# A change to a kernel

A Trainium2 kernel in Tile for eight cores. Each change is traced through the code before it is run; then its result is given, and at the end why.

## The inputs

From the reference program:

~~~python
D_MODEL = 2048
BATCH = 1
SEQ = 512
DEPTH = 1
W_CONV = D_MODEL // 2
CONV_GROUPS = 8
W_MLSTM = D_MODEL - W_CONV
N_HEADS_M = 4
HEAD_DIM_M = W_MLSTM // N_HEADS_M
CONV_WIDTH = 3
CHUNK = 64
D_FF = 5632
LN_EPS = 1e-5
HEAD_NORM_EPS = 1e-6
N_IN = 3 * W_CONV + 4 * W_MLSTM + 2 * N_HEADS_M
kernel_name = "hybrid_shortconv_mlstm_convffn_deepnorm"
_drawn_inputs = setup_float32
def setup_float32(seed: int = 0) -> dict:
    key = jax.random.key(0)
    ks = jax.random.split(key, 16)
    beta = (8 * DEPTH) ** -0.25
    nrm = jax.random.normal
    x = nrm(ks[0], (BATCH, SEQ, D_MODEL), jnp.float32)
    col_scale = jnp.ones((N_IN,), jnp.float32)
    col_scale = col_scale.at[2 * W_CONV:3 * W_CONV].set(beta)
    col_scale = col_scale.at[3 * W_CONV + 2 * W_MLSTM:3 * W_CONV + 3 * W_MLSTM].set(beta)
    w_in = nrm(ks[1], (DEPTH, D_MODEL, N_IN), jnp.float32) * (D_MODEL ** -0.5) * col_scale
    b_i = 0.1 * nrm(ks[2], (DEPTH, N_HEADS_M), jnp.float32)
    b_f = jnp.linspace(3.0, 6.0, N_HEADS_M, dtype=jnp.float32) + 0.1 * nrm(ks[3], (DEPTH, N_HEADS_M), jnp.float32)
    b_gates = jnp.concatenate([b_i, b_f], axis=-1)
    w_sc_conv = nrm(ks[4], (DEPTH, CONV_WIDTH, W_CONV), jnp.float32) * (CONV_WIDTH ** -0.5)
    mh_gain = 1.0 + 0.02 * nrm(ks[5], (DEPTH, W_MLSTM), jnp.float32)
    w_out = nrm(ks[6], (DEPTH, D_MODEL, D_MODEL), jnp.float32) * (D_MODEL ** -0.5) * beta
    ln1_g = 1.0 + 0.02 * nrm(ks[7], (DEPTH, D_MODEL), jnp.float32)
    ln1_b = 0.02 * nrm(ks[8], (DEPTH, D_MODEL), jnp.float32)
    w_up = nrm(ks[9], (DEPTH, D_MODEL, 2 * D_FF), jnp.float32) * (D_MODEL ** -0.5)
    w_ffn_conv = nrm(ks[10], (DEPTH, CONV_WIDTH, 2 * D_FF), jnp.float32) * (CONV_WIDTH ** -0.5)
    b_ffn_conv = 0.02 * nrm(ks[11], (DEPTH, 2 * D_FF), jnp.float32)
    w_down = nrm(ks[12], (DEPTH, D_FF, D_MODEL), jnp.float32) * (D_FF ** -0.5) * beta
    ln2_g = 1.0 + 0.02 * nrm(ks[13], (DEPTH, D_MODEL), jnp.float32)
    ln2_b = 0.02 * nrm(ks[14], (DEPTH, D_MODEL), jnp.float32)
    return {"x": x, "w_in": w_in, "b_gates": b_gates, "w_sc_conv": w_sc_conv,
            "mh_gain": mh_gain, "w_out": w_out, "ln1_g": ln1_g, "ln1_b": ln1_b,
            "w_up": w_up, "w_ffn_conv": w_ffn_conv, "b_ffn_conv": b_ffn_conv,
            "w_down": w_down, "ln2_g": ln2_g, "ln2_b": ln2_b}
def setup_float32(seed=0):
    import zlib
    import numpy as np
    out = dict(_drawn_inputs(seed))
    spreads = {}
    factors = {'mh_gain': 21.367,
     'ln1_g': 2.709,
     'ln1_b': 2.721,
     'b_ffn_conv': 6.774,
     'ln2_g': 7.7,
     'ln2_b': 7.74}
    for name, (base, spread) in spreads.items():
        noise = np.random.default_rng([zlib.crc32(name.encode()), seed]).standard_normal(out[name].shape)
        drawn = base * np.exp(spread * noise) if base else spread * noise
        out[name] = __import__('jax').numpy.asarray(drawn.astype(out[name].dtype))
    for name, factor in factors.items():
        out[name] = (out[name] * factor).astype(out[name].dtype)
    return out
def setup_inputs():
    return {k: jnp.asarray(v).astype(jnp.bfloat16) for k, v in setup_float32(0).items()}
~~~

## The kernel

This version passes the check below. Lines that stand in the diff are not repeated here, as marked.

~~~python
from concourse import bass, mybir
from concourse.libnrt import (
    PhysicalAddress,
    TRN2_NUM_CORES_PER_NODE,
    get_dma_mask_from_physical,
    logical_to_physical_core_id,
)
S = 512
D = 2048
FF = 5632
ALPHA = 2.0 ** 0.25
LN_EPS = 1e-5
HN_EPS = 1e-6
GROUPS = [list(range(8))]
# ... lines 15 to 28 stand in the diff
    for lg, p in enumerate(phys):
        q = phys[lg ^ 1]
        out[p] = (q, get_dma_mask_from_physical(p, q))
    return out
def kernel(tc, ins, outs):
    nc = tc.nc
    bf = mybir.dt.bfloat16
    f32 = mybir.dt.float32
    A = mybir.ActivationFunctionType
    M = mybir.AluOpType
    E = mybir.EngineType
    ds = bass.ds
    pid = nc.partition_id()
    x, w_in, w_up, w_dn, w_out = ins["x"], ins["w_in"], ins["w_up"], ins["w_down"], ins["w_out"]
    same = _partners(0) == _partners(1)
    ctxs = []
    def enter(c):
        v = c.__enter__()
        ctxs.append(c)
        return v
    P = enter(tc.sbuf_pool(name="per", bufs=1))
    PS = enter(tc.psum_pool(name="ps", bufs=6))
    PT = enter(tc.psum_pool(name="pt", bufs=2))
    def mm_tile():
        return PS.tile([128, 512], f32, name="mm", tag="mm")
    CA = 256
    wua = P.tile([128, 2, 8, 2, CA], bf, name="wua")
    wub = P.tile([128, 2, 8, 2, 704 - CA], bf, name="wub")
    wuh = P.tile([128, 2, 8, 2, 64], bf, name="wuh")
    zg = [P.tile([128, 8, S], bf, name=f"zg{j}") for j in range(2)]
    prm = P.tile([128, 128], bf, name="prm")
    prb = P.tile([64, 128], bf, name="prb")
    pe_ = P.tile([128, 36], f32, name="pe_")
    pf = P.tile([128, 44], f32, name="pf")
    gb = P.tile([128, 16, 2], bf, name="gb")
    own = P.tile([128, 2, 2], f32, name="own")
    idb = P.tile([128, 128], bf, name="idb")
    idf = P.tile([128, 128], f32, name="idf")
    onesf = P.tile([128, 128], f32, name="onesf")
    triu = P.tile([128, 128], f32, name="triu")
    mhalf = P.tile([128, 4], f32, name="mhalf")
    l2g = P.tile([128, 256], bf, name="l2g")
    l2b = P.tile([128, 256], bf, name="l2b")
    zb = P.tile([128, 2, S], bf, name="zb")
    x1a = P.tile([128, 2, S], bf, name="x1a")
    rbc = P.tile([128, S], f32, name="rbc")
    nbc = P.tile([128, S], f32, name="nbc")
    GB = P.tile([128, 11, 2], f32, name="GB")
    stg = P.tile([128, 8, 8], f32, name="stg")
    junk = P.tile([1, 4], f32, name="junk")
    early_cm = tc.sbuf_pool(name="early", bufs=1)
# ... lines 80 to 102 stand in the diff
                            fill=0.0, base=0, channel_multiplier=-1)
    nc.gpsimd.affine_select(out=triu[:], in_=onesf[:], pattern=[[1, 128]], compare_op=M.is_ge,
                            fill=0.0, base=0, channel_multiplier=-1)
    bgt = P.tile([128, 8], bf, name="bgt")
    bg = P.tile([128, 2], f32, name="bg")
    nc.scalar.dma_start(out=bgt[:], in_=ins["b_gates"][0:1, :].broadcast_to([128, 8]))
    nc.scalar.dma_start(out=prb[0:3, :], in_=ins["w_sc_conv"][0])
# ... lines 110 to 119 stand in the diff
    nc.scalar.activation(junk[:, 0:1], junk[:, 0:1], A.Softplus)
    q = nc.gpsimd
    wfc, bfc = ins["w_ffn_conv"], ins["b_ffn_conv"]
    nc.vector.tensor_copy(idb[:], idf[:])
# ... lines 124 to 182 stand in the diff
    nF = W.tile([128, 4], f32, name="nF", bufs=1)
    dga = W.tile([128, 4, 128], f32, name="dga", bufs=1)
    Mb = W.tile([128, S], f32, name="Mb", bufs=1)
    nc.scalar.activation(sp_[:], gs[:, :, ds(head + 4, 1)].rearrange("p b o -> p (b o)"), A.Softplus, scale=-1.0, bias=bg[:, 1:2])
# ... lines 187 to 197 stand in the diff
        nc.vector.scalar_tensor_tensor(acol[:], gs[:, :, ds(head, 1)].rearrange("p b o -> p (b o)"), bg[:, 0:1], Fp[:],
                                       op0=M.add, op1=M.add)
# ... lines 200 to 206 stand in the diff
            nc.tensor.matmul(abp[:, b * 128:(b + 1) * 128], lhsT=onesf[:], rhs=dga[:, b, :], start=True, stop=True)
        nc.vector.tensor_tensor_scan(Mb[:], abp[:], dga[:].rearrange("p b c -> p (b c)"), 0.0, op0=M.max, op1=M.bypass)
    ptp = PT.tile([128, 36], bf, name="tp", tag="tp")
# ... lines 210 to 219 stand in the diff
        Dm = W.tile([128, n], f32, name=f"Dm{b}", bufs=1)
        nc.scalar.activation(Dm[:, 0:n], Mb[:, b * 128:S], A.Exp, bias=acol[:, b:b + 1], scale=-1.0)
        nc.gpsimd.affine_select(out=Dm[:, 0:128], in_=Dm[:, 0:128], pattern=[[1, 128]], compare_op=M.is_ge,
                                fill=0.0, base=0, channel_multiplier=-1)
        Dms.append(Dm)
    mx = W.tile([128, 4, 128], f32, name="mx", tag="fa", bufs=3)
# ... lines 226 to 285 stand in the diff
            for s in range(b + 1):
                nc.tensor.matmul(npz.rearrange("p (h e) -> p h e", h=2), lhsT=ST[s][:, (b - s) * 128:(b - s + 1) * 128],
                                 rhs=vall[:, :, s, :], start=(s == 0), stop=(s == b))
# ... lines 289 to 299 stand in the diff
    nc.vector.reciprocal(dn_[:, 1], dn_[:, 0])
    nc.vector.tensor_tensor(dn_[:, 2], mv[:, :, 1], dn_[:, 1], op=M.mult)
    nc.vector.tensor_tensor(dn_[:, 2], dn_[:, 2], dn_[:, 1], op=M.mult)
    nc.vector.tensor_scalar(dn_[:, 2], dn_[:, 2], HN_EPS, None, op0=M.add)
    nc.gpsimd.tensor_tensor(dn_[:, 3], dn_[:, 2], mhalf[:], op=M.pow)
    nc.vector.tensor_tensor(dn_[:, 3], dn_[:, 3], dn_[:, 1], op=M.mult)
    for b in range(4):
        nc.vector.tensor_scalar(hn[:, b, :], nps[b // 2][:, (b % 2) * 256:(b % 2) * 256 + 128], mv[:, b, 0:1],
                                dn_[:, 3, b:b + 1], op0=M.subtract, op1=M.mult)
    htp = PT.tile([128, S], bf, name="tp", tag="tp")
# ... lines 310 to 317 stand in the diff
        for r in range(8):
            nc.tensor.matmul(zp[j][:], lhsT=wo[:, 8 * half + r, j * 128:(j + 1) * 128], rhs=src[:, r, :],
                             start=(half == 0 and r == 0), stop=(half == 1 and r == 7))
    def w_mm(out, i, j, r, rhs, start, stop):
        if i < 10:
            c = (i // 2) * 128
            w = wua[:, j, r, i % 2, c:c + 128] if c < CA else wub[:, j, r, i % 2, c - CA:c - CA + 128]
            nc.tensor.matmul(out, lhsT=w, rhs=rhs, start=start, stop=stop)
        else:
            nc.tensor.matmul(out, lhsT=wuh[:, j, r].rearrange("p h c -> p (h c)"), rhs=rhs, start=start, stop=stop)
    gbp = PS.tile([128, 11, 2], f32, name="mm", tag="mm")
    gbw = mm_tile()
# ... lines 330 to 336 stand in the diff
    hgs = W.tile([128, S], f32, name="hgs", tag="fa", bufs=3)
# ... lines 338 to 350 stand in the diff
    zs = [W.tile([128, S], bf, name=f"zs{j}", bufs=1) for j in range(2)]
    sq = [W.tile([128, S], bf, name=f"sq{j}", bufs=1) for j in range(2)]
# ... lines 353 to 360 stand in the diff
    load_up(wub, CA, 704 - CA, 1, 1)
    for _ in range(4):
        nc.tensor.matmul(gbw[:], lhsT=wo[:, 0, 0:128], rhs=ycv[:, 0, :], start=True, stop=True)
    for b in range(4):
        for o in range(2):
            for j in range(2):
                src = sq[j][:] if o else zb[:, j, :]
                nc.tensor.matmul(stp[:, b, o:o + 1], lhsT=src[:, b * 128:(b + 1) * 128], rhs=onesb[:],
# ... lines 369 to 376 stand in the diff
    L_cm = tc.sbuf_pool(name="late", bufs=1)
    L = L_cm.__enter__()
    w2_cm = tc.sbuf_pool(name="wk2", bufs=2)
    W = w2_cm.__enter__()
    hg = [L.tile([128, 8, S], bf, name=f"hg{i}") for i in range(5)]
    wd = L.tile([128, 8, 5, 256], bf, name="wd")
    wdh = L.tile([128, 4, 256], bf, name="wdh")
    hh = L.tile([128, 8, S], bf, name="hh")
    st2g = L.tile([128, 4, 8, 6], f32, name="st2g")
    yog = [L.tile([128, 8, 256], bf, name=f"yog{b}") for b in range(4)]
    cc_cm = tc.collective(replica_groups=GROUPS,
                          shared_outs=[t[:] for t in hg] + [hh[0:64], st2g[:]] + [t[:] for t in yog], sems=14)
    wdr = w_dn[0].rearrange("(r f) c -> f r c", r=8)
    for h in range(2):
        nc.sync.dma_start(out=wdh[64 * h:64 * h + 64], in_=wdr[640:704].rearrange("f (r h) c -> f h r c", h=2)[:, h])
    for j in range(5):
        for r in range(0, 8, 4):
            nc.sync.dma_start(out=wd[:, r:r + 4, j, :], in_=wdr[j * 128:(j + 1) * 128, r:r + 4])
    ups = {}
    gq = [(gi, j, r) for gi in (10, 5, 4, 7, 6, 9, 8) for j in range(2) for r in range(8)]
    def up_mm(i, js=(0, 1), ng=0):
        for j in js:
            for r in range(8):
                w_mm(ups[i][:], i, j, r, zg[j][:, r, :], j == 0 and r == 0, j == 1 and r == 7)
# ... lines 401 to 411 stand in the diff
    mu = W.tile([128, 4], f32, name="mu", bufs=1)
    v1 = W.tile([128, 4], f32, name="v1", bufs=1)
    v2 = W.tile([128, 4], f32, name="v2", bufs=1)
    rs = W.tile([128, 4, 2], f32, name="rs", bufs=1)
    nc.vector.tensor_scalar(mu[:], tot[:, :, 0], 1.0 / D, None, op0=M.mult)
    nc.vector.tensor_tensor(v1[:], mu[:], mu[:], op=M.mult)
    nc.vector.scalar_tensor_tensor(v2[:], tot[:, :, 1], 1.0 / D, v1[:], op0=M.mult, op1=M.subtract)
    nc.vector.tensor_scalar(v2[:], v2[:], 0.0, LN_EPS, op0=M.max, op1=M.add)
    nc.gpsimd.tensor_tensor(rs[:, :, 0], v2[:], mhalf[:], op=M.pow)
    nc.vector.scalar_tensor_tensor(rs[:, :, 1], mu[:], -1.0, rs[:, :, 0], op0=M.mult, op1=M.mult)
    dgs = {}
    for o in range(2):
        for b in range(4):
            dg = W.tile([128, 128], f32, name="dg", bufs=8)
            nc.vector.tensor_scalar(dg[:], idf[:], rs[:, b, o:o + 1], None, op0=M.mult)
            dgs[b, o] = dg
    up_mm(1, (1,))
    for o, t in ((0, rbc), (1, nbc)):
        bp = PT.tile([128, S], f32, name="tp", tag="tp")
        for b in range(4):
            nc.tensor.matmul(bp[:, b * 128:(b + 1) * 128], lhsT=onesf[:], rhs=dgs[b, o][:], start=True, stop=True)
        nc.scalar.copy(t[:], bp[:])
    cc = cc_cm.__enter__()
    sems = cc.sems
    ub = [L.tile([128, S + 2], bf, name=f"u{i}") for i in range(3)]
    for u in ub:
        nc.gpsimd.memset(u[:, 0:2], 0.0)
    accs = {}
    nbs = {}
    us = {}
    cnt = [0]
    def tap(i):
        return [pf[:, t * 5 + i // 2 + 15 * (i % 2):][:, 0:1] if i < 10 else pf[:, 30 + t:31 + t] for t in range(3)]
    def nbias(i):
        nb = W.tile([128, S], bf, name="nb", bufs=3)
        nc.gpsimd.tensor_scalar(nb[:], nbc[:], GB[:, i, 0:1], GB[:, i, 1:2], op0=M.mult, op1=M.add)
        nbs[i] = nb
    def s1(i):
        tt = W.tile([128, S], bf, name="tt")
        nc.vector.tensor_tensor(tt[:], ups[i][:], rbc[:], op=M.mult)
        u = ub[cnt[0] % 3]
        cnt[0] += 1
        nc.vector.tensor_tensor(u[:, 2:S + 2], tt[:], nbs[i][:], op=M.add)
        bc = pf[:, 33 + 5 * (i % 2) + i // 2:][:, 0:1] if i < 10 else pf[:, 43:44]
        a0 = W.tile([128, S], bf, name="a0")
        nc.scalar.activation(a0[:], u[:, 2:S + 2], A.Identity, scale=tap(i)[2], bias=bc)
        b1 = W.tile([128, S], bf, name="b1")
        nc.scalar.activation(b1[:], u[:, 1:S + 1], A.Copy, scale=tap(i)[1])
        us[i] = (u, a0, b1)
    def s3(i):
        u, a0, b1 = us[i]
        a1 = W.tile([128, S], bf, name="a1")
        nc.vector.tensor_tensor(a1[:], b1[:], a0[:], op=M.add)
        a2 = W.tile([128, S], bf, name="a2", bufs=4)
        nc.vector.scalar_tensor_tensor(a2[:], u[:, 0:S], tap(i)[0], a1[:], op0=M.mult, op1=M.add)
        accs[i] = a2
    sgs = {}
    def g1(i):
        sg = W.tile([128, S], bf, name="sg")
        if i == 10:
            nc.scalar.activation(sg[0:64, :], accs[10][64:128, :], A.Silu)
        else:
            nc.scalar.activation(sg[:], accs[i][:], A.Silu)
        sgs[i] = sg
    def g2(i):
        h = W.tile([128, S], bf, name="h")
        if i == 10:
            nc.vector.tensor_tensor(h[0:64, :], sgs[i][0:64, :], accs[10][0:64, :], op=M.mult)
            cc.remote_dma_broadcast_einops(hh[0:64], h[0:64, :], remote_sem=sems[5], repeat="R p f -> S p R f")
            cc.wait_inc(sems[5], 16, acquire=[hh[0:64]])
            hv = hh[:].rearrange("p (r h) f -> p h r f", h=2)
            nc.sync.dma_start(out=hv[64:128, 0], in_=hv[0:64, 1])
        else:
            jt = i // 2
            nc.vector.tensor_tensor(h[:], sgs[i][:], accs[i - 1][:], op=M.mult)
            cc.remote_dma_broadcast_einops(hg[jt][:], h[:], remote_sem=sems[jt], repeat="R p f -> S p R f")
            cc.wait_inc(sems[jt], 16, acquire=[hg[jt][:]])
    xt = [W.tile([128, S], f32, name=f"xt{j}", bufs=1) for j in range(2)]
    rq = []
    for j in range(2):
        rq += [lambda j=j: nc.gpsimd.tensor_tensor(xt[j][:], zb[:, j, :], rbc[:], op=M.mult),
               lambda j=j: nc.gpsimd.tensor_tensor(xt[j][:], xt[j][:], nbc[:], op=M.add),
               lambda j=j: nc.gpsimd.tensor_scalar(xt[j][:], xt[j][:], own[:, 0, j:j + 1], own[:, 1, j:j + 1], op0=M.mult, op1=M.add),
               lambda j=j: nc.gpsimd.tensor_scalar(x1a[:, j, :], xt[j][:], ALPHA, None, op0=M.mult)]
    for j in range(2):
        nc.vector.tensor_copy(wuh[:, j], wub[:, j, :, :, 640 - CA:704 - CA])
    seq = (1, 0, 3, 2, 10, 5, 4, 7, 6, 9, 8)
    nbias(1)
    nbias(0)
    def tail_(i):
        s3(i)
        if i % 2 or i == 10:
            g1(i)
        elif i % 2 == 0:
            g2(i + 1)
    for n_, i in enumerate(seq):
        prev = seq[n_ - 1] if n_ else None
        if 0 < n_ < 4:
            up_mm(i, (1,), 5)
            if n_ == 3:
                nc.scalar.copy(GB[:, 4:11, :], gbp[:, 4:11, :])
        elif n_ >= 4:
            ups[i] = mm_tile()
            up_mm(i)
        s1(i)
        for m_ in {2: (), 3: (4, 5)}.get(n_, (n_ + 2,)):
            if m_ < len(seq):
                nbias(seq[m_])
        if prev is not None and prev != 9:
            tail_(prev)
        if prev == 5:
            g2(10)
        for _ in range(2):
            if n_ >= 3 and rq:
                rq.pop(0)()
        if i == 9:
            tail_(9)
    tail_(8)
    dps = [mm_tile() for _ in range(4)]
    def dn_res(b):
        for j in range(2):
            nc.tensor.matmul(dps[b][:, j * 128:(j + 1) * 128], lhsT=x1a[:, j, b * 128:(b + 1) * 128], rhs=idb[:],
                             start=False, stop=False)
    def dn(b, jt, last=False):
        for r in range(8):
            if jt == 5:
                if r % 2 == 0:
                    nc.tensor.matmul(dps[b][:, 0:256], lhsT=hh[:, r, b * 128:(b + 1) * 128], rhs=wdh[:, r // 2, :],
                                     start=False, stop=False)
            else:
                nc.tensor.matmul(dps[b][:, 0:256], lhsT=hg[jt][:, r, b * 128:(b + 1) * 128], rhs=wd[:, r, jt, :],
                                 start=(jt == 0 and r == 0), stop=(last and r == 7))
    def fin_a(b):
        bs = W.tile([128, 6], f32, name="bs2")
        nc.vector.bn_stats(bs[:], dps[b][:, 0:256])
        cc.remote_dma_broadcast_einops(st2g[:, b], bs[:], remote_sem=sems[6 + b], repeat="R p f -> S p R f")
        cc.wait_inc(sems[6 + b], 16, acquire=[st2g[:, b]])
    def fin_b(b):
        mv = W.tile([128, 2], f32, name="mv2")
        nc.vector.bn_aggr(mv[:], st2g[:, b].rearrange("p r c -> p (r c)"))
        v = W.tile([128, 1], f32, name="v3")
        nc.vector.tensor_scalar(v[:], mv[:, 1:2], LN_EPS, None, op0=M.add)
        nc.gpsimd.tensor_tensor(v[:], v[:], mhalf[:, 0:1], op=M.pow)
        y = W.tile([128, 256], f32, name="yo1")
        nc.vector.scalar_tensor_tensor(y[:], dps[b][:, 0:256], mv[:, 0:1], l2g[:], op0=M.subtract, op1=M.mult)
        yo = W.tile([128, 256], bf, name="yo")
# ... lines 558 to 566 stand in the diff
        for jt in (5, 1, 2, 3):
            dn(b, jt)
    dn(0, 4, True)
    fin_a(0)
    dn(1, 4, True)
    fin_a(1)
    fin_b(0)
    fin_b(1)
    for b in (2, 3):
        dn(b, 0)
        dn_res(b)
        for jt in (5, 1, 2, 3):
            dn(b, jt)
        dn(b, 4, True)
        fin_a(b)
        fin_b(b)
    cc_cm.__exit__(None, None, None)
    w2_cm.__exit__(None, None, None)
    L_cm.__exit__(None, None, None)
    for c in reversed(ctxs):
        c.__exit__(None, None, None)
~~~

## The check

Each version is built for the chip and then run in the instruction-level simulator with its race detector on. The run must end, and the outputs must be finite and agree with the reference within bounds. A version can fail by a data race, a semaphore race, a deadlock, NaN or inf, wrong values, a read of memory that it has not written, or a refusal by the build. The simulator fills memory that was never written with NaN and refuses most reads of bytes that still belong to an earlier tile. Tile gives a tile its slot at its first write; tiles of one tag take their slots in the order in which the code first writes them, while other ready work may be reordered; a deadlock over slots is found when the kernel is built.

## Change 1, to the kernel above

~~~diff
--- before.py
+++ after.py
@@ -15,14 +15,19 @@
 NODE = TRN2_NUM_CORES_PER_NODE
 def input_shard_spec():
     c = ("core_a", "core_b", "hbm")
+    p = ("hbm", "core_a", "core_b")
     return {
-        "w_out": (None, None, c),
-        "w_down": (None, None, c),
+        "x": (None, None, "hbm"),
+        "w_in": (None, "hbm", None),
+        "w_out": (None, None, p),
+        "w_down": (None, None, p),
         "w_sc_conv": (None, None, c),
         "mh_gain": (None, c),
-        "ln2_g": (None, c),
-        "ln2_b": (None, c),
+        "ln2_g": (None, p),
+        "ln2_b": (None, p),
     }
+def _col(r):
+    return 4 * (r % 2) + r // 2
 def _partners(node_id_4):
     phys = [logical_to_physical_core_id(lg, node_id_4, trn_type="TRN2") for lg in range(NODE)]
     out = {}
@@ -80,23 +85,38 @@
     EP = early_cm.__enter__()
     w1_cm = tc.sbuf_pool(name="wk1", bufs=2)
     W = w1_cm.__enter__()
-    xT = EP.tile([128, 16, S], bf, name="xT")
+    xT = EP.tile([128, 8, S], bf, name="xT")
     wo = EP.tile([128, 16, 256], bf, name="wo")
     ycv = EP.tile([128, 8, S], bf, name="ycv")
     yml = EP.tile([128, 8, S], bf, name="yml")
-    mqk = EP.tile([128, 2, S], bf, name="mqk")
-    pqk = EP.tile([128, 2, S], bf, name="pqk")
+    sqk = EP.tile([128, 4, S], bf, name="sqk")
+    rqk = EP.tile([128, 4, S], bf, name="rqk")
+    mqk = EP.tile([128, 4, S], bf, name="mqk")
+    sgt = EP.tile([128, 4, 8], f32, name="sgt")
+    rgt = EP.tile([128, 4, 8], f32, name="rgt")
+    sv = EP.tile([128, 2, S], bf, name="sv")
+    rv = EP.tile([128, 2, S], bf, name="rv")
+    sc = EP.tile([128, 2, 2, S], bf, name="sc")
+    rc = EP.tile([128, 2, S], bf, name="rc")
+    sb_ = EP.tile([128, 2, S], bf, name="sb_")
+    rb = EP.tile([128, S], bf, name="rb")
+    so = EP.tile([128, 2, S], bf, name="so")
+    ro = EP.tile([128, S], bf, name="ro")
     vall = EP.tile([128, 2, 4, 128], bf, name="vall")
     onesb = EP.tile([128, 1], bf, name="onesb")
-    win = EP.tile([128, 16, 7, 128], bf, name="win")
-    wg = EP.tile([128, 16, 8], bf, name="wg")
+    win = EP.tile([128, 8, 7, 256], bf, name="win")
+    wg = EP.tile([128, 8, 8], bf, name="wg")
     warm = EP.tile([128, S], bf, name="warm")
     head = pid // 2
+    par = pid % 2
     enter(tc.manual_schedule())
     nc.vector.memset(warm[:], 0.0)
     wir = w_in[0, :, 0:7168].rearrange("(k p) (j c) -> p k j c", p=128, j=7)
     def load_win(k0, kn, j, e=nc.sync):
-        e.dma_start(out=win[:, k0:k0 + kn, j, :], in_=wir[:, k0:k0 + kn, j, ds(pid * 128, 128)])
+        e.dma_start(out=win[:, k0:k0 + kn, j, :], in_=wir[:, k0:k0 + kn, j, ds(head * 256, 256)])
+    for k in range(8):
+        nc.sync.dma_start_transpose(out=xT[:, k, :], in_=x[0, :, k * 128:(k + 1) * 128])
+        nc.scalar.dma_start(out=win[:, k, 3:6, :], in_=wir[:, k, 3:6, ds(head * 256, 256)])
     nc.gpsimd.dma_start(out=wg[:], in_=w_in[0, :, 7168:7176].rearrange("(k p) c -> p k c", p=128))
     nc.vector.memset(onesf[:], 1.0)
     nc.gpsimd.affine_select(out=idf[:], in_=onesf[:], pattern=[[1, 128]], compare_op=M.is_equal,
@@ -110,10 +130,9 @@
     nc.scalar.dma_start(out=prb[3:4, :], in_=ins["mh_gain"][0:1, :])
     nc.scalar.dma_start(out=prb[4:20, :], in_=ins["ln1_g"][0].rearrange("(j c) -> j c", c=128))
     nc.scalar.dma_start(out=prb[20:36, :], in_=ins["ln1_b"][0].rearrange("(j c) -> j c", c=128))
-    for c in range(4):
-        for k in range(4 * c, 4 * c + 4):
-            nc.sync.dma_start_transpose(out=xT[:, k, :], in_=x[0, :, k * 128:(k + 1) * 128])
-            nc.gpsimd.dma_start(out=win[:, k, 2:6, :], in_=wir[:, k, 2:6, ds(pid * 128, 128)])
+    for j in (2, 1):
+        for k in range(0, 8, 2):
+            load_win(k, 2, j, nc.gpsimd)
     nc.vector.memset(mhalf[:], -0.5)
     nc.vector.memset(onesb[:], 1.0)
     nc.vector.memset(junk[:], 0.0)
@@ -124,59 +143,79 @@
     wt = PS.tile([128, S], f32, name="mm", tag="mm")
     for _ in range(6):
         nc.tensor.matmul(wt[:], lhsT=warm[:, 0:128], rhs=warm[:], start=True, stop=True)
-    for j in (1, 0, 6):
-        for c in range(2):
-            load_win(8 * c, 8, j)
+    for j in (0, 6):
+        for k in range(0, 8, 2):
+            load_win(k, 2, j)
     wor = w_out[0].rearrange("(k p) c -> p k c", p=128)
-    for k in range(0, 16, 4):
-        nc.sync.dma_start(out=wo[:, k:k + 4, :], in_=wor[:, k:k + 4, :])
-    wur = w_up[0].rearrange("(r j p) f -> p j r f", j=2, p=128)
+    for k in range(0, 16, 2):
+        nc.sync.dma_start(out=wo[:, k:k + 2, :], in_=wor[:, k:k + 2, :])
+    wur = w_up[0].rearrange("(h r j p) f -> p j r h f", h=2, r=4, j=2, p=128)
     def load_up(t, c0, cn, j, st_):
         for r in range(0, 8, st_):
             for h, base in ((0, 0), (1, FF)):
-                nc.sync.dma_start(out=t[:, j, r:r + st_, h, :],
-                                  in_=wur[:, j, r:r + st_, ds(pid * 704 + base + c0, cn)])
+                src = wur[:, j, r // 2, :, :] if st_ == 2 else wur[:, j, r // 2, r % 2:r % 2 + 1, :]
+                nc.sync.dma_start(out=t[:, j, r:r + st_, h, :], in_=src[:, :, ds(pid * 704 + base + c0, cn)])
     load_up(wua, 0, CA, 0, 2)
     load_up(wua, 0, CA, 1, 2)
     load_up(wub, CA, 704 - CA, 0, 1)
     cc_cm = tc.collective(replica_groups=GROUPS,
-                          shared_outs=[ycv[:], yml[:], zg[0][:], zg[1][:], pqk[:], vall[:], stg[:]], sems=7)
-    qp, kp, vp, chp = mm_tile(), mm_tile(), mm_tile(), mm_tile()
+                          shared_outs=[ycv[:], yml[:], zg[0][:], zg[1][:], stg[:], rgt[:], rqk[:], rv[:], rc[:], rb[:], ro[:]], sems=11)
+    g1t = [mm_tile() for _ in range(6)]
     gp = PT.tile([128, 4, 8], f32, name="tp", tag="tp")
-    nc.tensor.matmul(gp[:].rearrange("p b c -> p (b c)"), lhsT=warm[:, 0:128], rhs=warm[:, 0:32], start=True, stop=False)
-    for k in range(16):
-        for t, j in ((qp, 3), (kp, 4), (vp, 5), (chp, 2)):
-            nc.tensor.matmul(t[:], lhsT=win[:, k, j, :], rhs=xT[:, k, :], start=(k == 0), stop=(k == 15))
+    def p1(i, k):
+        j, h = 3 + i // 2, i % 2
+        nc.tensor.matmul(g1t[i][:], lhsT=win[:, k, j, h * 128:(h + 1) * 128], rhs=xT[:, k, :], start=(k == 0), stop=(k == 7))
+    def p1g(k):
         for b in range(4):
             nc.tensor.matmul(gp[:, b, :], lhsT=xT[:, k, b * 128:(b + 1) * 128], rhs=wg[:, k, :],
-                             start=False, stop=(k == 15 and b == 3))
-    vT = W.tile([128, S], bf, name="vT", bufs=1)
-    gs = W.tile([128, 4, 8], f32, name="gs", bufs=1)
-    nc.scalar.mul(mqk[:, 0, :], qp[:], 1.0 / 16.0)
-    nc.vector.tensor_copy(vT[:], vp[:])
-    nc.vector.tensor_copy(bg[:, 0:1], bgt[:, ds(head, 1)])
-    nc.vector.tensor_scalar(bg[:, 1:2], bgt[:, ds(head + 4, 1)], -1.0, None, op0=M.mult)
-    nc.vector.tensor_copy(gs[:], gp[:])
-    nc.scalar.copy(mqk[:, 1, :], kp[:])
+                             start=False, stop=(k == 7 and b == 3))
+    nc.tensor.matmul(gp[:].rearrange("p b c -> p (b c)"), lhsT=warm[:, 0:128], rhs=warm[:, 0:32], start=True, stop=False)
+    KM = 5
+    for k in range(KM):
+        for i in range(6):
+            p1(i, k)
+        if k > 0:
+            p1g(k - 1)
+    for k in range(KM, 8):
+        p1(0, k)
+    for k in range(KM - 1, 8):
+        p1g(k)
+    for i in range(1, 6):
+        for k in range(KM, 8):
+            p1(i, k)
+    nc.vector.tensor_copy(sgt[:], gp[:])
+    nc.scalar.mul(sqk[:, 0, :], g1t[0][:], 1.0 / 16.0)
+    nc.scalar.mul(sqk[:, 1, :], g1t[1][:], 1.0 / 16.0)
+    nc.vector.tensor_copy(sqk[:, 2, :], g1t[2][:])
+    nc.vector.tensor_copy(sqk[:, 3, :], g1t[3][:])
+    nc.scalar.copy(sv[:, 0, :], g1t[4][:])
     def proj(j, mids={}):
-        t = mm_tile()
+        ts = [mm_tile(), mm_tile()]
         for k in range(16):
             if k in mids:
                 mids[k]()
-            nc.tensor.matmul(t[:], lhsT=win[:, k, j, :], rhs=xT[:, k, :], start=(k == 0), stop=(k == 15))
-        return t
-    xdone = W.tile([128, 16], bf, name="xdone", bufs=1)
+            nc.tensor.matmul(ts[k // 8][:], lhsT=win[:, k % 8, j, (k // 8) * 128:(k // 8) * 128 + 128], rhs=xT[:, k % 8, :],
+                             start=(k % 8 == 0), stop=(k % 8 == 7))
+        return ts
+    xdone = W.tile([128, 8], bf, name="xdone", bufs=1)
     nc.gpsimd.tensor_copy(xdone[:], xT[:, :, 0])
     cc = cc_cm.__enter__()
     sems = cc.sems
     npeer = bin(_partners(0)[0][1]).count("1")
-    def pair_send(dst_ap, src_ap, sem):
+    def pair_send(dst_ap, src, sem):
         for arm in tc.SwitchCoreId([E.Pool], n=NODE if same else 4 * NODE):
             dst, mask = _partners(arm.node_id_4 & 1)[arm.pa.phys]
             pa = PhysicalAddress.from_phys(dst)
-            cc.remote_dma(dst_ap, src_ap, remote_sem=sem, pid=pa.pnc, routing_id=pa.rid, dma_engine_mask=mask)
+            cc.remote_dma(dst_ap, src(1 - arm.logical % 2), remote_sem=sem, pid=pa.pnc, routing_id=pa.rid, dma_engine_mask=mask)
         cc.wait_inc(sem, npeer, acquire=[dst_ap])
-    pair_send(pqk[:], mqk[:], sems[0])
+    pair_send(rgt[:], lambda h: sgt[:], sems[0])
+    gs = W.tile([128, 4, 8], f32, name="gs", bufs=1)
+    nc.vector.tensor_copy(bg[:, 0:1], bgt[:, ds(head, 1)])
+    nc.vector.tensor_scalar(bg[:, 1:2], bgt[:, ds(head + 4, 1)], -1.0, None, op0=M.mult)
+    nc.vector.tensor_tensor(gs[:], sgt[:], rgt[:], op=M.add)
+    nc.vector.tensor_copy(sv[:, 1, :], g1t[5][:])
+    pair_send(rqk[:], lambda h: sqk[:], sems[1])
+    pair_send(rv[:], lambda h: sv[:], sems[2])
     sp_ = W.tile([128, 4], f32, name="sp_", bufs=1)
     pre = W.tile([128, 4], f32, name="pre", bufs=1)
     acol = W.tile([128, 4], f32, name="acol", bufs=1)
@@ -187,11 +226,9 @@
     nc.scalar.activation(junk[:, 0:1], junk[:, 0:1], A.Exp)
     nc.vector.memset(pre[:, 0:1], 0.0)
     nc.vector.tensor_tensor_scan(pre[:, 1:4], sp_[:, 0:3], sp_[:, 0:3], 0.0, op0=M.add, op1=M.bypass)
-    vtp = PT.tile([128, S], bf, name="tp", tag="tp")
     Fp = PT.tile([128, 4], f32, name="tp", tag="tp")
-    def mid_v():
-        for b in range(4):
-            nc.tensor.transpose(vtp[:, b * 128:(b + 1) * 128], vT[:, b * 128:(b + 1) * 128], idb[:])
+    vtp = PT.tile([128, 2, S], bf, name="tp", tag="tp")
+    vT = W.tile([128, 2, S], bf, name="vT", bufs=1)
     def mid_F():
         nc.tensor.matmul(Fp[:], lhsT=triu[:], rhs=sp_[:], start=True, stop=False)
         nc.tensor.matmul(Fp[:], lhsT=onesf[:], rhs=pre[:], start=False, stop=True)
@@ -200,7 +237,17 @@
         for b in range(4):
             nc.vector.tensor_scalar(dga[:, b, :], idf[:], acol[:, b:b + 1], None, op0=M.mult)
         nc.vector.tensor_copy(nF[:], Fp[:])
-        nc.vector.tensor_copy(vall[:, 0], vtp[:].rearrange("p (b e) -> p b e", b=4))
+        nc.vector.tensor_tensor(mqk[:], sqk[:], rqk[:], op=M.add)
+        nc.vector.tensor_tensor(vT[:, 0:1], sv[:, ds(par, 1)], rv[:, ds(par, 1)], op=M.add)
+        nc.vector.tensor_tensor(vT[:, 1:2], sv[:, ds(1 - par, 1)], rv[:, ds(1 - par, 1)], op=M.add)
+    def mid_v():
+        for h in range(2):
+            for b in range(4):
+                nc.tensor.transpose(vtp[:, h, b * 128:(b + 1) * 128], vT[:, h, b * 128:(b + 1) * 128], idb[:])
+        nc.vector.tensor_copy(vall[:], vtp[:].rearrange("p h (b e) -> p h b e", b=4))
+    chp = proj(2, {12: mid_F})
+    for h in range(2):
+        nc.scalar.copy(sc[:, h, 0, :], chp[h][:])
     abp = mm_tile()
     def mid_ab():
         for b in range(4):
@@ -210,10 +257,9 @@
     def mid_p():
         nc.tensor.transpose(ptp[:], prb[0:36, :], idb[0:36, 0:36])
         nc.scalar.copy(pe_[:], ptp[:])
-    cc_sb = W.tile([128, S], bf, name="ccsb", bufs=1)
-    nc.scalar.copy(cc_sb[:], chp[:])
-    ccp = proj(1, {4: mid_v, 6: mid_F, 12: mid_p, 13: mid_ab})
-    pair_send(vall[:, 1], vall[:, 0], sems[6])
+    ccp = proj(1, {0: mid_p, 4: mid_ab, 12: mid_v})
+    for h in range(2):
+        nc.scalar.copy(sc[:, h, 1, :], ccp[h][:])
     Dms = []
     for b in range(4):
         n = S - 128 * b
@@ -226,60 +272,26 @@
     emn = W.tile([128, 4], f32, name="emn", bufs=1)
     nc.gpsimd.tensor_tensor(mx[:], Mb[:].rearrange("p (b c) -> p b c", b=4), idf[:].unsqueeze(1).to_broadcast([128, 4, 128]), op=M.mult)
     nc.gpsimd.tensor_copy(gb[:].rearrange("p k two -> p two k"), pe_[:, 4:36].rearrange("p (two k) -> p two k", two=2))
-    nc.gpsimd.tensor_copy(own[:, 0, :], pe_[:, ds(4 + 2 * pid, 2)])
-    nc.gpsimd.tensor_copy(own[:, 1, :], pe_[:, ds(20 + 2 * pid, 2)])
+    nc.gpsimd.tensor_copy(own[:, 0, :], pe_[:, ds(4 + 8 * par + 2 * head, 2)])
+    nc.gpsimd.tensor_copy(own[:, 1, :], pe_[:, ds(20 + 8 * par + 2 * head, 2)])
     ch = W.tile([128, S + 2], bf, name="ch", bufs=1)
     nc.gpsimd.memset(ch[:, 0:2], 0.0)
+    xo = W.tile([128, 2, S], bf, name="xo", bufs=1)
+    nc.gpsimd.tensor_copy(xo[:], xT[:, ds(head * 2, 2), :])
+    xg = W.tile([128, 2, S], f32, name="xg", bufs=1)
+    for j in range(2):
+        nc.gpsimd.tensor_scalar(xg[:, j, :], xo[:, j, :], own[:, 0, j:j + 1], ALPHA, op0=M.mult, op1=M.mult)
+    pair_send(rc[:], lambda h: sc[:, h], sems[3])
     sps = [mm_tile(), mm_tile(), mm_tile()]
     spo = [sps[0][:, 0:512], sps[1][:, 0:384], sps[2][:, 0:256], sps[2][:, 256:384]]
     def mid_sc():
       for b in range(4):
-        nc.tensor.matmul(spo[b], lhsT=mqk[:, 1, b * 128:(b + 1) * 128], rhs=mqk[:, 0, b * 128:S], start=True, stop=False)
-        nc.tensor.matmul(spo[b], lhsT=pqk[:, 1, b * 128:(b + 1) * 128], rhs=pqk[:, 0, b * 128:S], start=False, stop=True)
-    nc.vector.tensor_tensor(ch[:, 2:S + 2], ccp[:], cc_sb[:], op=M.mult)
-    cbp = proj(0, {12: mid_sc})
-    t0 = W.tile([128, S], f32, name="t0", tag="fa", bufs=3)
-    t1 = W.tile([128, S], f32, name="t1", tag="fa", bufs=3)
-    nc.scalar.activation(t0[:], ch[:, 2:S + 2], A.Copy, scale=pe_[:, 2:3])
-    ST = []
-    for b in range(4):
-        n = S - 128 * b
-        st = W.tile([128, n], bf, name=f"st{b}", bufs=1)
-        nc.vector.tensor_tensor(st[:, 0:n], spo[b], Dms[b][:, 0:n], op=M.mult)
-        ST.append(st)
-    nc.vector.scalar_tensor_tensor(t1[:], ch[:, 1:S + 1], pe_[:, 1:2], t0[:], op0=M.mult, op1=M.add)
-    nc.vector.scalar_tensor_tensor(t0[:], ch[:, 0:S], pe_[:, 0:1], t1[:], op0=M.mult, op1=M.add)
-    xo = W.tile([128, 2, S], bf, name="xo", bufs=1)
-    nc.gpsimd.tensor_copy(xo[:], xT[:, ds(pid * 2, 2), :])
-    xg = W.tile([128, 2, S], f32, name="xg", bufs=1)
-    for j in range(2):
-        nc.gpsimd.tensor_scalar(xg[:, j, :], xo[:, j, :], own[:, 0, j:j + 1], ALPHA, op0=M.mult, op1=M.mult)
-    ymine = W.tile([128, S], bf, name="ymine", bufs=1)
-    nc.vector.tensor_tensor(ymine[:], cbp[:], t0[:], op=M.mult)
-    cc.remote_dma_broadcast_einops(ycv[:], ymine[:], remote_sem=sems[1], repeat="R p f -> S p R f")
-    cc.wait_inc(sems[1], 16, acquire=[ycv[:]])
-    nc.gpsimd.memset(prm[:], 0.0)
-    q = nc.gpsimd
-    for h, base in ((0, 0), (1, FF)):
-        for t in range(3):
-            q.dma_start(out=prm[h * 15 + t * 5:h * 15 + t * 5 + 5, :],
-                        in_=wfc[0, t, ds(pid * 704 + base, 640)].rearrange("(j c) -> j c", c=128))
-        q.dma_start(out=prm[30:33, h * 64:h * 64 + 64], in_=wfc[0, :, ds(pid * 704 + base + 640, 64)])
-        q.dma_start(out=prm[33 + 5 * h:38 + 5 * h, :],
-                    in_=bfc[0, ds(pid * 704 + base, 640)].rearrange("(j c) -> j c", c=128))
-        q.dma_start(out=prm[43:44, h * 64:h * 64 + 64], in_=bfc[0:1, ds(pid * 704 + base + 640, 64)])
-    q.dma_start(out=l2g[:], in_=ins["ln2_g"][0:1, :].broadcast_to([128, 256]))
-    q.dma_start(out=l2b[:], in_=ins["ln2_b"][0:1, :].broadcast_to([128, 256]))
-    mc = W.tile([128, 4], f32, name="mc", bufs=1)
-    nc.vector.tensor_reduce(mc[:], mx[:], axis=mybir.AxisListType.X, op=M.add)
-    nc.vector.tensor_tensor(mc[:], nF[:], mc[:], op=M.subtract)
-    nc.scalar.activation(emn[:], mc[:], A.Exp)
-    hg2 = W.tile([128, 1], f32, name="hg2", bufs=1)
-    nc.vector.tensor_scalar(hg2[:], pe_[:, 3:4], 0.5, None, op0=M.mult)
+        for h in range(2):
+            nc.tensor.matmul(spo[b], lhsT=mqk[:, 2 + h, b * 128:(b + 1) * 128], rhs=mqk[:, h, b * 128:S], start=(h == 0), stop=(h == 1))
     hn = W.tile([128, 4, 128], bf, name="hn", bufs=1)
     dnp = PT.tile([128, 4], f32, name="tp", tag="tp")
-    nps = [mm_tile(), mm_tile()]
     mv = W.tile([128, 4, 2], f32, name="mv", bufs=1)
+    nps = []
     def mid_num():
         for b in range(4):
             npz = nps[b // 2][:, (b % 2) * 256:(b % 2) * 256 + 256]
@@ -289,11 +301,48 @@
             for s in range(b + 1):
                 nc.tensor.matmul(dnp[:, b:b + 1], lhsT=ST[s][:, (b - s) * 128:(b - s + 1) * 128], rhs=onesb[:],
                                  start=(s == 0), stop=(s == b))
-    op_ = proj(6, {8: mid_num})
+    ST = []
+    for b in range(4):
+        n = S - 128 * b
+        st = W.tile([128, n], bf, name=f"st{b}", bufs=1)
+        nc.vector.tensor_tensor(st[:, 0:n], spo[b], Dms[b][:, 0:n], op=M.mult)
+        ST.append(st)
+    cbp = proj(0, {0: mid_sc})
+    for h in range(2):
+        nc.scalar.copy(sb_[:, h, :], cbp[h][:])
+    pair_send(rb[:], lambda h: sb_[:, h], sems[4])
+    chc = W.tile([128, 2, S], bf, name="chc", bufs=1)
+    nc.vector.tensor_tensor(chc[:], sc[:, ds(par, 1)].rearrange("p o a s -> p (o a) s"), rc[:], op=M.add)
+    nc.vector.tensor_tensor(ch[:, 2:S + 2], chc[:, 0, :], chc[:, 1, :], op=M.mult)
+    t0 = W.tile([128, S], f32, name="t0", tag="fa", bufs=3)
+    t1 = W.tile([128, S], f32, name="t1", tag="fa", bufs=3)
+    nc.scalar.activation(t0[:], ch[:, 2:S + 2], A.Copy, scale=pe_[:, 2:3])
+    nc.vector.scalar_tensor_tensor(t1[:], ch[:, 1:S + 1], pe_[:, 1:2], t0[:], op0=M.mult, op1=M.add)
+    nc.vector.scalar_tensor_tensor(t0[:], ch[:, 0:S], pe_[:, 0:1], t1[:], op0=M.mult, op1=M.add)
+    mc = W.tile([128, 4], f32, name="mc", bufs=1)
+    nc.vector.tensor_reduce(mc[:], mx[:], axis=mybir.AxisListType.X, op=M.add)
+    nc.vector.tensor_tensor(mc[:], nF[:], mc[:], op=M.subtract)
+    nc.scalar.activation(emn[:], mc[:], A.Exp)
+    hg2 = W.tile([128, 1], f32, name="hg2", bufs=1)
+    nc.vector.tensor_scalar(hg2[:], pe_[:, 3:4], 0.5, None, op0=M.mult)
+    op_ = [mm_tile(), mm_tile()]
+    nps += [mm_tile(), mm_tile()]
+    mid_num()
     for b in range(4):
         bs = W.tile([128, 6], f32, name="bs")
         nc.vector.bn_stats(bs[:], nps[b // 2][:, (b % 2) * 256:(b % 2) * 256 + 256])
         nc.vector.bn_aggr(mv[:, b, :], bs[:])
+    ymine = W.tile([128, S], bf, name="ymine", bufs=1)
+    cbs = W.tile([128, S], bf, name="cbs", bufs=1)
+    nc.vector.tensor_tensor(cbs[:], sb_[:, ds(par, 1)].rearrange("p o s -> p (o s)"), rb[:], op=M.add)
+    nc.vector.tensor_tensor(ymine[:], cbs[:], t0[:], op=M.mult)
+    cc.remote_dma_broadcast_einops(ycv[:], ymine[:], remote_sem=sems[5], repeat="R p f -> S p R f")
+    cc.wait_inc(sems[5], 16, acquire=[ycv[:]])
+    for k in range(16):
+        nc.tensor.matmul(op_[k // 8][:], lhsT=win[:, k % 8, 6, (k // 8) * 128:(k // 8) * 128 + 128], rhs=xT[:, k % 8, :],
+                         start=(k % 8 == 0), stop=(k % 8 == 7))
+    for h in range(2):
+        nc.scalar.copy(so[:, h, :], op_[h][:])
     dn_ = W.tile([128, 4, 4], f32, name="dn", bufs=1)
     nc.vector.scalar_tensor_tensor(dn_[:, 1], dnp[:], -1.0, emn[:], op0=M.mult, op1=M.max)
     nc.vector.tensor_tensor(dn_[:, 0], dnp[:], dn_[:, 1], op=M.max)
@@ -310,8 +359,11 @@
     def mid_h():
         for b in range(4):
             nc.tensor.transpose(htp[:, b * 128:(b + 1) * 128], hn[:, b, :], idb[:])
+    pair_send(ro[:], lambda h: so[:, h], sems[6])
+    os_ = W.tile([128, S], bf, name="os_", bufs=1)
+    nc.vector.tensor_tensor(os_[:], so[:, ds(par, 1)].rearrange("p o s -> p (o s)"), ro[:], op=M.add)
     th = W.tile([128, S], f32, name="th", tag="fa", bufs=3)
-    nc.scalar.activation(th[:], op_[:], A.Tanh, scale=0.5)
+    nc.scalar.activation(th[:], os_[:], A.Tanh, scale=0.5)
     nc.scalar.activation(junk[:, 1:2], junk[:, 1:2], A.Silu)
     zp = [mm_tile(), mm_tile()]
     def zmm(j, half, src):
@@ -330,7 +382,7 @@
     def gb_mm(i, js=(0, 1)):
         for j in js:
             for r in range(8):
-                w_mm(gbp[:, i, :], i, j, r, gb[:, 2 * r + j, :], j == 0 and r == 0, j == 1 and r == 7)
+                w_mm(gbp[:, i, :], i, j, r, gb[:, 2 * _col(r) + j, :], j == 0 and r == 0, j == 1 and r == 7)
     gb_mm(0)
     zmm(0, 0, ycv)
     mid_h()
@@ -338,13 +390,22 @@
     nc.vector.tensor_scalar(hgs[:], htp[:], hg2[:], None, op0=M.mult)
     ymm = W.tile([128, S], bf, name="ymm", bufs=1)
     nc.vector.scalar_tensor_tensor(ymm[:], th[:], 1.0, hgs[:], op0=M.add, op1=M.mult)
-    cc.remote_dma_broadcast_einops(yml[:], ymm[:], remote_sem=sems[2], repeat="R p f -> S p R f")
-    cc.wait_inc(sems[2], 16, acquire=[yml[:]])
+    cc.remote_dma_broadcast_einops(yml[:], ymm[:], remote_sem=sems[7], repeat="R p f -> S p R f")
+    cc.wait_inc(sems[7], 16, acquire=[yml[:]])
+    nc.gpsimd.memset(prm[:], 0.0)
+    q = nc.gpsimd
+    for h, base in ((0, 0), (1, FF)):
+        for t in range(3):
+            q.dma_start(out=prm[h * 15 + t * 5:h * 15 + t * 5 + 5, :],
+                        in_=wfc[0, t, ds(pid * 704 + base, 640)].rearrange("(j c) -> j c", c=128))
+        q.dma_start(out=prm[30:33, h * 64:h * 64 + 64], in_=wfc[0, :, ds(pid * 704 + base + 640, 64)])
+        q.dma_start(out=prm[33 + 5 * h:38 + 5 * h, :],
+                    in_=bfc[0, ds(pid * 704 + base, 640)].rearrange("(j c) -> j c", c=128))
+        q.dma_start(out=prm[43:44, h * 64:h * 64 + 64], in_=bfc[0:1, ds(pid * 704 + base + 640, 64)])
+    q.dma_start(out=l2g[:], in_=ins["ln2_g"][0:1, :].broadcast_to([128, 256]))
+    q.dma_start(out=l2b[:], in_=ins["ln2_b"][0:1, :].broadcast_to([128, 256]))
     zmm(1, 0, ycv)
     gb_mm(1)
-    ptq = PT.tile([128, 44], bf, name="tp", tag="tp")
-    nc.tensor.transpose(ptq[:], prm[0:44, :], idb[0:44, 0:44])
-    nc.scalar.copy(pf[:], ptq[:])
     gb_mm(2)
     gb_mm(3)
     stp = PT.tile([128, 4, 2], f32, name="tp", tag="tp")
@@ -353,8 +414,8 @@
     for j in range(2):
         zmm(j, 1, yml)
         nc.vector.scalar_tensor_tensor(zs[j][:], zp[j][:], own[:, 0, j:j + 1], xg[:, j, :], op0=M.mult, op1=M.add)
-        cc.remote_dma_broadcast_einops(zg[j][:], zs[j][:], remote_sem=sems[3 + j], repeat="R p f -> S p R f")
-        cc.wait_inc(sems[3 + j], 16, acquire=[zg[j][:]])
+        cc.remote_dma_broadcast_einops(zg[j][:], zs[j][:], remote_sem=sems[8 + j], repeat="R p f -> S p R f")
+        cc.wait_inc(sems[8 + j], 16, acquire=[zg[j][:]])
         nc.vector.scalar_tensor_tensor(zb[:, j, :], xo[:, j, :], ALPHA, zp[j][:], op0=M.mult, op1=M.add)
         nc.scalar.activation(sq[j][:], zb[:, j, :], A.Square)
     nc.vector.memset(wub[:, 1, 0, :, 0:1], 0.0)
@@ -369,8 +430,8 @@
                                  start=(j == 0), stop=(j == 1))
     sts = W.tile([128, 8], f32, name="sts", bufs=1)
     nc.vector.tensor_copy(sts[:], stp[:].rearrange("p b o -> p (b o)"))
-    cc.remote_dma_broadcast_einops(stg[:], sts[:], remote_sem=sems[5], repeat="R p f -> S p R f")
-    cc.wait_inc(sems[5], 16, acquire=[stg[:]])
+    cc.remote_dma_broadcast_einops(stg[:], sts[:], remote_sem=sems[10], repeat="R p f -> S p R f")
+    cc.wait_inc(sems[10], 16, acquire=[stg[:]])
     cc_cm.__exit__(None, None, None)
     w1_cm.__exit__(None, None, None)
     early_cm.__exit__(None, None, None)
@@ -401,11 +462,14 @@
                 for _ in range(ng):
                     if gq:
                         gi, gj, gr = gq.pop(0)
-                        w_mm(gbp[:, gi, :], gi, gj, gr, gb[:, 2 * gr + gj, :], gj == 0 and gr == 0, gj == 1 and gr == 7)
+                        w_mm(gbp[:, gi, :], gi, gj, gr, gb[:, 2 * _col(gr) + gj, :], gj == 0 and gr == 0, gj == 1 and gr == 7)
     for i in (1, 0, 3, 2):
         ups[i] = mm_tile()
         up_mm(i, (0,))
     nc.scalar.copy(GB[:, 0:4, :], gbp[:, 0:4, :])
+    ptq = PT.tile([128, 44], bf, name="tp", tag="tp")
+    nc.tensor.transpose(ptq[:], prm[0:44, :], idb[0:44, 0:44])
+    nc.scalar.copy(pf[:], ptq[:])
     tot = W.tile([128, 4, 2], f32, name="tot", bufs=1)
     nc.vector.tensor_reduce(tot[:].rearrange("p b o -> p (b o)"), stg[:].rearrange("p r c -> p c r"),
                             axis=mybir.AxisListType.X, op=M.add)
@@ -558,9 +622,9 @@
         nc.vector.scalar_tensor_tensor(yo[:], y[:], v[:], l2b[:], op0=M.mult, op1=M.add)
         cc.remote_dma_broadcast_einops(yog[b][:], yo[:], remote_sem=sems[10 + b], repeat="R p f -> S p R f")
         cc.wait_inc(sems[10 + b], 16, acquire=[yog[b][:]])
-        for r in range(0, 8, 4):
-            nc.sync.dma_start(out=outs[0][0, b * 128:(b + 1) * 128, r * 256:(r + 4) * 256].rearrange("p (r c) -> p r c", r=4),
-                              in_=yog[b][:, r:r + 4])
+        for h in range(2):
+            nc.sync.dma_start(out=outs[0][0, b * 128:(b + 1) * 128, h * 1024:(h + 1) * 1024].rearrange("p (r c) -> p r c", r=4),
+                              in_=yog[b][:, h::2])
     for b in (0, 1):
         dn(b, 0)
         dn_res(b)
~~~

### Trace

1. The diff in order, without judgement.
- Input spec: `x` and the rows of `w_in` are split over "hbm"; `w_out`, `w_down` and `ln2_*` go to order `p`; `_col` is new.
- Early pool: `xT`, `win` and `wg` have 8 K blocks; new `sqk`, `rqk`, `sgt`, `rgt`, `sv`, `rv`, `sc`, `rc`, `sb_`, `rb`, `so`, `ro`; `pqk` goes.
- Loads are reordered; `load_up` is re-indexed.
- Collective: new shared outputs, `sems=11`.
- Projections: six tiles `g1t`, gates in `gp`, `proj` returns two tiles; `pair_send` takes a function of the half.
- `vtp` has two halves and `mid_v` moves; `chp` becomes `proj(2)`.
- `mid_sc` reads `mqk`; the block making `ST` and the call `proj(0, ...)` move.
- The `op_` matmuls, the pair sends of `rb` and `ro`, and the `prm` loads move.
- `sems[7]` to `sems[10]`, `_col` in the gain products, `ptq` later, output stores by parity.

2. Do rows and columns agree under the new split? With `p`, core r owns block `4*(r%2)+r//2` of 256 columns. For r=0, 3, 7 this gives 0, 5, 7. `wur` uses "(h r j p)": slot r reads h=r%2 and inner index r//2, hence row 1024h+256(r//2), the same blocks. `own` starts at 4+8*par+2*head; core 3 gives 14, and 4+2*5=14. `xo` takes local blocks 2*head and 2*head+1 of its half, so global 8*par+2*head. The store `yog[b][:, h::2]` writes r=h, h+2, h+4, h+6 at column 1024h. All agree.

3. Is `load_up` shaped right? With `st_=2`, `wur[:, j, r // 2, :, :]` is [p, 2, f] against `t[:, j, r:r+2, h, :]`. With `st_=1`, the slice `r % 2:r % 2 + 1` leaves [p, 1, f]. Both match.

4. Do the halves add to the right thing? Core `pid` loads 256 columns at `head*256`; its own 128 are half `par`, at head*256+par*128 = 128*pid. The sender picks `1 - arm.logical % 2`, the partner's half, and the receiver adds `sc[:, ds(par, 1)]`. For `vT`, half 0 is own and half 1 the partner's, as in the old `vall`. The values agree. Each pair send has its own semaphore, `sems[0]` to `sems[4]` and `sems[6]`; broadcasts use 5, 7, 8, 9, 10. That is eleven, each used once.

5. Does space suffice? Sizes per partition, rounded to 32 bytes. The permanent pool is 77,984. The early pool is `xT`, `wo`, `ycv`, `yml` 32,768; the three qk tiles 12,288; gates 256; `sv`, `rv` 4,096; `sc` 4,096; `rc` 2,048; `sb_` 2,048; `rb` 1,024; `so` 2,048; `ro` 1,024; `vall` 2,048; `onesb` 32; `win` 28,672; `wg` 128; `warm` 1,024: together 93,600. The printed `wk1` tiles come to about 38,944: `dga` and `Mb` 4,096, `Dm` 5,120, tag `fa` 6,144, `ch` 1,056, `xo` 2,048, `xg` 4,096, `st` 2,560, `hn` 1,024, `chc` 2,048, `vT` 2,048, `ymine` and `cbs` 2,048, `os_` and `ymm` 2,048, `zs` and `sq` 4,096, small ones about 512. The sum is 210,528. The Trainium skill's SBUF page leaves about 208 KiB, 212,992 bytes. About 2.3 KB remain, so space is tight.

6. Do the PSUM slots turn over up to the scores? `wt` takes one slot; `g1t[0]` to `g1t[5]` are first written in that order at k=0, and the sixth reuses the slot of `wt`, which has no reader. `chp[0]` needs `g1t[0]` read by `nc.scalar.mul(sqk[:, 0, :], ...)`, and `chp[1]` needs the next. Then come `ccp[0]`, `abp` at k=4, and `ccp[1]` at k=8, on the slots of `g1t[2]`, `g1t[3]`, `g1t[4]`. All those readers are earlier in the code. `g1t[5]` is read by the copy to `sv[:, 1, :]`, which stands behind the `gs` sum on VectorE; that sum waits for `sgt` and for `rgt`, whose send depends on `sgt`. No cycle appears.

7. `vtp` is [128, 2, 512] in bf16, 2,048 bytes, one bank. The transposes run at `12: mid_v` in `proj(1)`, after `mid_F` wrote `vT`. In `gp` the warm-up matmul carries `start=True` and multiplies zeros; the later ones add. The old gate pattern is kept over eight blocks, with k from 0 to 7 each issued once: 0 to 3 in the first loop and 4 to 7 after.

8. Who writes `sps` before its readers? The writer is only in `def mid_sc():`, which issues `nc.tensor.matmul(spo[b], lhsT=mqk[:, 2 + h, ...], ..., start=(h == 0), stop=(h == 1))`. A definition issues nothing. The only printed call is through `cbp = proj(0, {0: mid_sc})`, where `mids[0]()` runs at k=0.

9. Where does the reader stand? The new order after `mid_num` is `ST = []`, then `for b in range(4):` with `nc.vector.tensor_tensor(st[:, 0:n], spo[b], Dms[b][:, 0:n], op=M.mult)`, and only then `cbp = proj(0, {0: mid_sc})`. The loop is at the indentation of the kernel body, so it executes as it is traced. For b=0, `spo[0]` is `sps[0][:, 0:512]`; for b=1, `sps[1][:, 0:384]`; for b=2 and 3, both parts of `sps[2]`. None has had a write.

10. Could an earlier call supply the data? The preceding proj calls carry `{12: mid_F}` and `{0: mid_p, 4: mid_ab, 12: mid_v}`; neither holds `mid_sc`. The lines that the diff leaves out before the hunk hold `mid_num`'s first matmul and are inside that function, and the hunk prints its neighbours. In the version before, `cbp = proj(0, {12: mid_sc})` preceded the `ST` loop; now the two are exchanged.

11. Could reordering repair it? Dependencies are tracked from the order of accesses in the code, so the multiply is a read with no earlier write, and the matmul becomes a write after that read. The order cannot turn round. The tile also gets its slot only at its first write, which lies after the read, so the read has no data of its own tile. At best it would see bytes of an earlier user of the tag, such as `chp` or `g1t`.

12. Do the remaining places matter? `nps += [mm_tile(), mm_tile()]` stands before `mid_num()`, so the list is full then; `ST` is filled too, although from the bad reads. `mid_num` writes `nps` first and the later loop over k writes `op_` afterwards, with later readers for both. `rb` is added after its `cc.wait_inc`, and `ro` likewise. `prm` is loaded before the transposed `ptq`. None of these fails earlier.

13. Forecast: the `ST` multiplies read `sps` before `mid_sc` has written it, on every schedule and every core. The first failure should be a refused read of a tile never written. A build that cannot place such a read, seen as a deadlock over the slot or a refusal, is the lesser possibility; the tight space of step 5 ranks below.

Verdict before the run: it reads memory that it has not written, or goes out of bounds (chance of passing: 3 in 100).

### Result

The version read memory that it had not written, or went out of bounds.

~~~text
concourse.bass_interp.WorkerFailure: Worker process crashed during simulation: 3 (exit code 1), 4 (exit code 1), 7 (exit code 1), 8 (exit code 1)
Worker 3 raised RuntimeError: Attempt to read data for psum tensor mm_992 (id: 17) accessed memory that's potentially conflicting with
- mm_266 (line 58, id: 7)
(The other workers' errors are in this exception's `raised`, and on stderr.)
~~~

## Trying a fix

Steps 8 to 11 found it: the `ST` multiplies precede `proj(0, {0: mid_sc})`. The unwritten tile is `mm_992` (id 17), likely `sps[0]`; `mm_266` (line 58, id 7) is another `mm` tile at that memory. A repair must write `sps` before the multiplies.

~~~diff
--- before.py
+++ after.py
@@ -302,4 +302,5 @@
                 nc.tensor.matmul(dnp[:, b:b + 1], lhsT=ST[s][:, (b - s) * 128:(b - s + 1) * 128], rhs=onesb[:],
                                  start=(s == 0), stop=(s == b))
+    cbp = proj(0, {0: mid_sc})
     ST = []
     for b in range(4):
@@ -308,5 +309,4 @@
         nc.vector.tensor_tensor(st[:, 0:n], spo[b], Dms[b][:, 0:n], op=M.mult)
         ST.append(st)
-    cbp = proj(0, {0: mid_sc})
     for h in range(2):
         nc.scalar.copy(sb_[:, h, :], cbp[h][:])
~~~

`mid_sc` now writes all four score regions before `ST` reads them, and `mid_num` still finds `ST` filled. The three `sps` tiles follow `g1t[5]`, `chp[0]` and `chp[1]` into their slots, and `cbp` follows `ccp[0]` and `abp`; every reader of those stands earlier, so no slot cycle appears. No space is added. The remaining risk is a second fault in the new pair sends. Chance of passing: 85 in 100.

The patched version passed the check.

The pass confirms that the score matmuls have to stand before the `ST` multiplies, and the check found no second fault behind them. It does not show which tile `mm_992` was; the patched version was not run on a chip. The patch cures the fault: `mid_sc` stays at k=0 of `proj(0, ...)`, and only the loop's place is given up. Calling `mid_sc` ahead of the loop is another place to mend it.

## Why change 1 failed

The rule is that a read is tied to the writes that stand before it in code order, and a tile gets its slot only at its first write, as the check's statement says. Scheduling therefore cannot put a later matmul ahead of the read. Before the change, the call that runs `mid_sc` preceded the `ST` loop.

A chip would be harmed too (not run): the multiply would take whatever bytes the bank holds, since by the Trainium skill's PSUM page nothing resets data within a process, and `ST` feeds the numerator and denominator matmuls.

The trace in hindsight. The forecast was right, and steps 8 and 9 decided it; both hold.

Step 1 lists the pair sends of `rb` and `ro` among the things that move, but they are new in this change.

The pass of the patched version settles the space doubt of step 5 and bears out that step 6 found no cycle, as the patch adds no tile and keeps the order of first writes in the `mm` tag.

To carry over. When a change moves a consumer loop in code that issues work through callbacks, find the call that runs the producing function, not its definition, and check that it comes before the first read of the tile.
